# A change to a kernel

A Trainium2 kernel in raw Bass. Each change is traced through the code before it is run; then its result is given, and at the end why.

## The inputs

From the reference program:

~~~python
D_MODEL = 1024
BATCH = 1
SEQ = 1024
DEPTH = 1
DEC_BATCH = 8
DEC_SEQ = 8
PAST_LEN = 1024
PAGE_SIZE = 128
D_ATTN = D_MODEL // 2
D_SSM = D_MODEL - D_ATTN
H_A = 4
DV = D_ATTN // H_A
DQK = DV // 2
Q_BLOCK = 128
SSM_CH = 16
SSM_GROUPS = D_SSM // SSM_CH
SSM_P = 64
PEER_HEADS = 8
PEER_KEYS = 128
PEER_EXPERTS = PEER_KEYS * PEER_KEYS
PEER_TOPK = 16
PEER_DKEY = 256
PEER_DHALF = PEER_DKEY // 2
PEER_BLOCK = 128
ALPHA = (2.0 * DEPTH) ** 0.25
BETA = (8.0 * DEPTH) ** -0.25
EPS = 1e-5
MASK_VALUE = -1e30
kernel_name = "hymba_diffattn_s5_peer_step"
~~~

The reference program's inputs, by name, type and shape:

~~~text
x_prompt: float32 [1, 1024, 1024]
x_sample: float32 [8, 8, 1024]
cache_k: float32 [1, 80, 128, 4, 2, 64]
cache_v: float32 [1, 80, 128, 4, 128]
state_ssm_re: float32 [1, 8, 32, 64]
state_ssm_im: float32 [1, 8, 32, 64]
page_table: int32 [8, 8]
w_in: float32 [1, 1024, 2048]
lambda_q1: float32 [1, 64]
lambda_k1: float32 [1, 64]
lambda_q2: float32 [1, 64]
lambda_k2: float32 [1, 64]
attn_subln_g: float32 [1, 128]
ssm_lambda_re: float32 [1, 32, 64]
ssm_lambda_im: float32 [1, 32, 64]
ssm_log_dt: float32 [1, 32]
ssm_b_re: float32 [1, 32, 64, 16]
ssm_b_im: float32 [1, 32, 64, 16]
ssm_c_re: float32 [1, 32, 16, 64]
ssm_c_im: float32 [1, 32, 16, 64]
ssm_d: float32 [1, 32, 16]
ssm_w_glu: float32 [1, 512, 512]
ssm_b_glu: float32 [1, 512]
w_out: float32 [1, 1024, 1024]
ln1_g: float32 [1, 1024]
ln1_b: float32 [1, 1024]
peer_w_q: float32 [1, 1024, 2048]
peer_q_g: float32 [1, 256]
peer_sub_keys: float32 [1, 8, 2, 128, 128]
peer_u: float32 [1, 16384, 1024]
peer_v: float32 [1, 16384, 1024]
ln2_g: float32 [1, 1024]
ln2_b: float32 [1, 1024]
~~~

## The kernel

This version passes the check below. Parts that the changes do not touch are left out, as marked.

~~~python
# ... lines 1 to 3 stand in the diff
import concourse.bass as bass
from concourse import mybir
from concourse.alu_op_type import AluOpType as ALU
F32 = mybir.dt.float32
I32 = mybir.dt.int32
U32 = mybir.dt.uint32
ACT = mybir.ActivationFunctionType
X = mybir.AxisListType.X
P = 128
DM = 1024
KC = DM // P
SEQ = 1024
NT = SEQ // P
DB, DS = 8, 8
SR = DB * DS
TR = SEQ + SR
DA = 512
H = 4
DQ = 64
DV = 128
G, C, SP_ = 32, 16, 64
GP = G // 2
L = 8
NCH = SEQ // L
NC = NCH + DB
PAST = 1024
PG = 8
EH = 8
TOP = 16
NK = EH * TOP
NKEY = 128
EPS = 1e-5
ALPHA = 2.0 ** 0.25
LAM_INIT = 0.8 - 0.6 * math.exp(0.0)
SLOPE = [2.0 ** (-8.0 * (h + 1) / H) for h in range(H)]
QSCALE = [DQ ** -0.5 / s for s in SLOPE]
MASKED = -1e34
LOW = -3.0e38
WB = SEQ - P
RING = 6
# ... lines 44 to 49 left out
        self.eng, self.sem, self.n = eng, sem, 0
# ... lines 51 to 57 left out
def build(nc, a, o):
    with ExitStack() as top:
# ... lines 60 to 62 left out
        def sem(name):
            if name not in sems:
                sems[name] = top.enter_context(nc.semaphore(name))
            return sems[name]
        ident = sb("ident", [P, P])
        kT = sb("kT", [P, H, TR])
        vrows = sb("vrows", [P, NT + 1, DA])
        neglam = sb("neglam", [P, 1])
        UV = sb("UV", [P, RING, 2 * DM])
        D = sb("D", [P, RING, SR])
# ... lines 73 to 78 left out
        bias = sb("bias", [P, SEQ + DS])
        subg = sb("subg", [P, DV])
        gk = sb("gk", [P, 2])
        id2 = sb("id2", [P, SR])
        small = sb("small", [P, 64])
# ... lines 84 to 101 left out
        bg = sb("bg", [P, 4])
        lamw = sb("lamw", [P, DQ])
        lams = sb("lams", [P, 4])
        psum = top.enter_context(nc.psum_tensor("psum", [P, 8, 512], F32))
        bank = [psum[:, i, :] for i in range(8)]
        scr_q = nc.dram_tensor("scr_q", (P, H, TR), F32, kind="Internal").ap()
        scr_s = nc.dram_tensor("scr_s", (P, H, TR), F32, kind="Internal").ap()
        scr_u = nc.dram_tensor("scr_u", (G, C, L, NC), F32, kind="Internal").ap()
# ... lines 110 to 122 left out
        w_tmp = cut(uvf, 2048, KC, DM)
# ... lines 124 to 126 left out
        kst = cut(home, 6656, 4, 256)
        tAB = cut(lngf, 0, 4, 8 * NCH)
        sS = vrows[:, 2:4, :].rearrange("p t n -> p (t n)").rearrange("p (q n) -> p q n", q=4)
        gate = vrows[:, 4:6, :].rearrange("p t n -> p (t n)").rearrange("p (q n) -> p q n", q=4)
        wg = cut(lngf, 2048, 4, DA)
        CP = zx[:, :].rearrange("p (n i m c) -> p n i m c", n=2, i=GP, m=L + 1)
# ... lines 133 to 138 left out
        BB = cut(zz, 1328, 2, GP, C)
# ... lines 140 to 145 left out
        T = bigA.rearrange("p (g c) -> p g c", g=G)
        W = zy[:, 0:2 * GP * P].rearrange("p (i n c) -> p i n c", i=GP, n=2)
        HP = zy[:, :].rearrange("p (n i c) -> p n i c", n=2, i=GP)
        K0 = tAB[0:C, :, :].rearrange("c a b -> c (a b)").rearrange("c (g m d) -> c g m d", g=G, m=L)
        V = kT[:, :, :].rearrange("p h t -> p (h t)").rearrange("p (n i c) -> p n i c", n=2, i=GP)
        U = vrows[:, :, :].rearrange("p t n -> p (t n)")[:, 0:G * NC].rearrange("p (g n) -> p g n", g=G)
        tA, tB = (tAB[:, 2 * n:2 * n + 2, :].rearrange("p a b -> p (a b)") for n in range(2))
        w_out = cut(home, 0, KC, DM)
# ... lines 154 to 165 left out
        E = zy[:, 0:2 * SEQ]
        keysT = cut(zy, 2048, 2 * EH, NKEY)
        qTh = cut(zy, 4096, 2, P)
        aT = cut(zz, 0, KC, P)
        qT = cut(zz, 1024, H, P)
        oT = qT
        sT = cut(zz, 1536, 4, P)
# ... lines 173 to 178 left out
        Kst = wq[:, :, :, :].rearrange("p s k n -> p s (k n)").rearrange("p s (g n) -> p s g n", n=DA)
        Ef = E
        Om = E[:, SEQ + 16:SEQ + 16 + DA]
# ... lines 182 to 190 stand in the diff
        vs_rows = o[7].rearrange("d b t h v -> (d b t) (h v)")
        def glu_block(b):
            return (32 * b, 32) if b < 4 else (NCH, DB)
        def w_slot(i):
            slot = wq[:, i % 3, :, :] if i % 3 < 2 else UV[:, RING - 1, :].rearrange("p (k n) -> p k n", k=KC)
# ... lines 196 to 203 left out
        def sp_startup(sp):
            def w_load(i):
                if i >= 3:
                    sp.wait_ge(sem("z_ps"), W_END[i - 3])
                slot, name, _ = w_slot(i)
                sp.dma_start(slot, a["w_in"][BLOCKS[i]]).then_inc(sem(name), 16)
# ... lines 210 to 212 left out
            for half in range(2):
                k4 = slice(4 * half, 4 * half + 4)
                sp.dma_start(w_slot(0)[0][:, k4, :], a["w_in"][BLOCKS[0]][:, k4, :]).then_inc(sem(f"first{half}"), 16)
                sp.dma_start(xTc[0][:, k4, :], a["x_T"][:, 1024 * half:1024 * half + 1024].rearrange("p (k n) -> p k n", k=4))\
                  .then_inc(sem(f"first{half}"), 16)
            x_load(1)
            x_load(2)
            w_load(1)
            w_load(2)
            for n in range(12):
                q, c = divmod(n, 3)
                t0, cols = CHUNK[c]
# ... lines 225 to 241 stand in the diff
                sp.wait_ge(sem("z_ev"), Q0 + n - 12 + 1)
                sp.dma_start(scr_q[:, h, t0:t0 + cols], st[:, n % 3, 0:cols]).then_inc(sem(f"st_out{n % 3}"), 16)
# ... lines 244 to 249 stand in the diff
            for s in range(3):
                sp.wait_ge(sem(f"st_out{s}"), 128)
            sp.wait_ge(sem("ss_hs"), 1)
            sp.dma_start(qT, scr_q[:, :, 0:P]).then_inc(sem("q_in"), 16)
# ... lines 254 to 257 left out
            sp.dma_start(wg, a["ssm_w_glu"]).then_inc(sem("wg_in"), 16)
            sp.wait_ge(sem("y_out"), 256)
# ... lines 260 to 266 stand in the diff
                sp.dma_start(k_rows[t * P:t * P + P, 256 * blk:256 * blk + 256], kst[:, n, :]).then_inc(sem("k_first"), 16)
            for q in range(4):
                src = scr_y[8 * q:8 * q + 8, :, :, :].rearrange("g c j n -> (g c) j n")
                sp.dma_start(yT1[:, q, :, :], src[:, :, 32:NC]).then_inc(sem("yT1_in"), 16)
            sp.dma_start(x1[:, 0, :], a["x_all"][0:P, :]).then_inc(sem("xin"), 16)
# ... lines 272 to 278 stand in the diff
                sp.dma_start(o[4 + n].rearrange("d b (i g) p -> (d b i) (g p)", g=2), hout[0:GP, n, :])\
                  .then_inc(sem("h_out"), 16)
                sp.dma_start(o[8 + n].rearrange("d b (i g) p -> (d b i) (g p)", g=2), hout[:, 2 + n, :])\
                  .then_inc(sem("h_out"), 16)
            for n in range(4):
                blk, t = divmod(n, 2)
# ... lines 285 to 293 stand in the diff
        def pe_startup(pe):
            def ring(n):
                if n >= 4:
                    pe.wait_ge(sem("z_ev"), n - 3)
                return bank[n % 4]
            def columns(n, i, q, c):
# ... lines 300 to 312 left out
                last.then_inc(sem("z_ps"), 1)
            def rows(n, i, t):
                slot, name, value = w_slot(i)
                pe.wait_ge(sem(name), value)
                out = ring(n)
                x = x_columns(t * P, P)
                for k in range(KC):
                    last = pe.matmul(out[:, 0:256], x[:, k, :], slot[:, k, :], start=k == 0, stop=k == KC - 1)
                last.then_inc(sem("z_ps"), 1)
            def k_columns(n):
                pe.wait_ge(sem("z_ev"), K_0 + n + 1)
                if n < 2:
                    pe.wait_ge(sem("ss_y"), GP // 3 + 1)
                else:
                    pe.wait_ge(sem("k_Tcopied"), n - 1)
                for c in range(2):
                    last = pe.transpose(bank[4 + n % 2][:, c * P:c * P + P], kst[:, n, c * P:(c + 1) * P], ident[:, :])
                last.then_inc(sem("k_T"), 1)
            for n in range(12):
                columns(U0 + n, n // 6, n // 3, n % 3)
            pe.wait_ge(sem("ident"), 1)
            pe.wait_ge(sem("ss_BP"), 1)
            for r in range(8):
                if r >= 2:
                    pe.wait_ge(sem("ss_Wcopied"), r - 1)
                for q in range(4):
                    n, i = divmod(4 * r + q, GP)
# ... lines 340 to 361 stand in the diff
                for n in range(2):
                    for s in range(2):
# ... lines 364 to 393 stand in the diff
                        pe.transpose(bank[6][0:GP, m * P:(m + 1) * P], s1[:, 20 + m, :], ident[:, :])
# ... lines 395 to 405 stand in the diff
                pe.wait_ge(sem("wg_in"), 16)
                pe.wait_ge(sem("yT0_in"), 64)
            if b == 1:
                pe.wait_ge(sem("yT1_in"), 64)
# ... lines 410 to 420 stand in the diff
        def pe_unit(pe, i):
            blk, t = divmod(i, 7)
            t += 2
            r = rows_of(t)
            pe.wait_ge(sem(f"w3_in{blk % 2}"), 16 * (blk // 2 + 1))
            if i in (0, 1):
                pe.wait_ge(sem("z_ev"), G0 + 20)
                pe.wait_ge(sem("gl_mul"), 20)
            elif i < 16:
                pe.wait_ge(sem("k_Tcopied"), 4 + i - 1)
# ... lines 431 to 442 left out
        def act_startup(act):
# ... lines 444 to 455 left out
            act.activation(lams[:, 2:4], lams[:, 0:2], ACT.Exp).then_inc(sem("lam_exp"), 1)
            act.wait_ge(sem("ss_arg"), 1)
            act.activation(s1[:, 5, :], s1[:, 4, :], ACT.Exp).then_inc(sem("ss_mag"), 1)
            act.wait_ge(sem("ss_arg"), 2)
            act.activation(s1[:, 8, :], s1[:, 7, :], ACT.Sin)
            act.activation(s1[:, 9, :], s1[:, 7, :], ACT.Sin, scale=0.5).then_inc(sem("ss_sin"), 1)
            def evict(n, u, scale):
                q, c = divmod(u % 12, 3)
                cols = CHUNK[c][1]
                act.wait_ge(sem("z_ps"), n + 1)
                if u >= 3:
                    act.wait_ge(sem(f"st_out{u % 3}"), 16 * (u // 3))
                if u < 12:
                    ins = act.activation(st[:, u % 3, 0:cols].rearrange("p (j n) -> p j n", j=L),
                                         bank[n % 4][:, 0:cols].rearrange("p (n j) -> p j n", j=L), ACT.Copy)
                else:
                    ins = act.activation(st[:, u % 3, 0:cols], bank[n % 4][:, 0:cols], ACT.Copy, scale=scale)
                ins.then_inc(sem("z_ev"), 1)
            for u in range(12):
                evict(U0 + u, u, 1.0)
            for r in range(8):
                act.wait_ge(sem("ss_Wps"), r + 1)
# ... lines 478 to 493 stand in the diff
                for q in range(2):
                    last = act.activation(U[:, 6 * r:6 * r + 2 * n, :].rearrange("p (i s) c -> p i s c", s=2)[:, :, q, :],
                                          bank[(4, 6)[r % 2] + q][:, 0:n * NC].rearrange("p (i c) -> p i c", i=n),
                                          ACT.Gelu)
                last.then_inc(sem("ss_y"), 1)
# ... lines 499 to 510 stand in the diff
                act.wait_ge(sem("z_ps"), V_0 + n + 1)
                act.activation(vrows[:, t, 256 * blk:256 * blk + 256], bank[(V_0 + n) % 4][:, 0:256], ACT.Copy)\
                   .then_inc(sem("z_ev"), 1)
        def act_glu(act, b):
            nn = glu_block(b)[1]
            if b == 0:
# ... lines 517 to 526 stand in the diff
            act.wait_ge(sem("gl_mul"), 4 * b + 4)
            act.dma_start(scr_s[:, :, L * n0:L * (n0 + nn)], sS[:, :, 0:L * nn]).then_inc(sem("s_out"), 16)
        def act_unit(act, i):
            blk, t = divmod(i, 7)
# ... lines 531 to 546 left out
            act.activation(row, src, ACT.Copy).then_inc(sem("r_ev"), 1)
            act.wait_ge(sem("r_ev"), i + 1)
            act.dma_start(dst[:, 256 * (blk % 2):256 * (blk % 2) + 256], row).then_inc(sem(name), 16)
        def dve_startup(dve, step):
# ... lines 551 to 567 left out
            for n in range(2):
                step(dve.tensor_tensor_reduce(out=lamw[:, :], in0=lamv[:, 2 * n, :], in1=lamv[:, 2 * n + 1, :],
                                              scale=1.0, scalar=0.0, op0=ALU.mult, op1=ALU.add,
                                              accum_out=lams[:, n:n + 1]))
# ... lines 572 to 635 left out
            dve.sem_inc(sem("ss_CP"), 1)
# ... lines 637 to 664 left out
                last.then_inc(sem("ss_Kcopied"), 1)
            dve.wait_ge(sem("ss_Kcopied"), 4)
            dve.wait_ge(sem("ident"), 1)
# ... lines 668 to 671 left out
            dve.sem_inc(sem("ss_K0"), 1)
# ... lines 673 to 675 left out
            dve.wait_ge(sem("T_in"), 16 * L)
            dve.wait_ge(sem("ss_Vcopied"), GP)
# ... lines 678 to 707 left out
            dve.sem_inc(sem("ss_HP"), 1)
# ... lines 709 to 718 left out
            dve.sem_inc(sem("ss_hs"), 1)
            dve_constants(dve, step)
            dve.sem_inc(sem("tAB_free"), 1)
# ... lines 722 to 725 left out
            for n in range(4):
                blk, t = divmod(n, 2)
                dve.wait_ge(sem("k_T"), n + 1)
# ... lines 729 to 741 stand in the diff
            tmp = lngf[:, 0:SEQ]
            step(dve.tensor_scalar(tmp, bias[:, 0:SEQ], 0.0, MASKED, ALU.is_gt, ALU.mult))
            step(dve.tensor_tensor(bias[:, 0:SEQ], bias[:, 0:SEQ], tmp, ALU.add))
            step(dve.tensor_tensor(id2[:, :], ident[:, 0:SR], ident[:, SR:P], ALU.add))
# ... lines 746 to 756 left out
            step(dve.tensor_scalar(headm[:, :], iot[:, 0:H], hf, None, ALU.is_equal))
            step(dve.tensor_scalar(slope, headm[:, 0:1], SLOPE[0], None, ALU.mult))
            for h in range(1, H):
                step(dve.scalar_tensor_tensor(out=slope, in0=headm[:, h:h + 1], scalar=SLOPE[h], in1=slope,
                                              op0=ALU.mult, op1=ALU.add))
            step(dve.memset(sel[:, :], 0.0))
# ... lines 763 to 768 stand in the diff
                dve.wait_ge(sem("z_ev"), G0 + 4 * b + q + 1)
                if q == 0 and b:
                    dve.wait_ge(sem("s_out"), 16 * b)
                    dve.wait_ge(sem("sT_copied"), 1)
                if b == 0 and q == 0:
                    dve.wait_ge(sem("y_out"), 256)
                last = dve.tensor_tensor(sS[:, q, 0:L * nn].rearrange("p (n j) -> p j n", j=L),
                                         y_block(q, n0, nn),
                                         gate[:, q, 0:L * nn].rearrange("p (j n) -> p j n", j=L), ALU.mult)
                last.then_inc(sem("gl_mul"), 1)
            if b == 0:
                dve.wait_ge(sem("gl_mul"), 4)
                dve.tensor_copy(sT, sS[:, :, 0:P]).then_inc(sem("sT_copied"), 1)
        def dve_unit_columns(dve, i):
            blk, t = divmod(i, 7)
# ... lines 784 to 786 left out
            dve.tensor_copy(kT[:, 2 * blk:2 * blk + 2, t * P:t * P + r],
                            bank[(1, 3)[i % 2]][:, 0:256].rearrange("p (h t) -> p h t", h=2)[:, :, :r])\
               .then_inc(sem("k_Tcopied"), 1)
# ... lines 790 to 794 left out
        def wait(eng, name, value):
            if value > 0:
                eng.wait_ge(sem(name), value)
# ... lines 798 to 814 left out
        def sp_pages(sp, b, kind, half):
            for pg in range(4 * half, 4 * half + 4):
                page = sp.value_load(pages[0:1, PG * b + pg:PG * b + pg + 1], min_val=0, max_val=ku.shape[0] - 1)
                src, dst, name = (ku, Kst[:, pg // 4, pg % 4, :], f"s_K{half}") if kind == "k" else \
                    (vu, vrows[:, pg, :], "s_V")
                sp.dma_start(dst, src[bass.ds(page, 1), :, :].rearrange("g t n -> (g t) n")).then_inc(sem(name), 16)
        def sp_front(sp, t):
            wait(sp, "h_ready", 2 * t)
            rows = rows_of(t)
            sp.dma_start(qT[:, :, :rows], scr_q[:, :, t * P:t * P + rows]).then_inc(sem("q_in"), 16)
            sp.dma_start(sT[:, :, :rows], scr_s[:, :, t * P:t * P + rows]).then_inc(sem("sT_in"), 16)
            if t == NT:
                wait(sp, "pages_in", 16)
                wait(sp, "q_ps", EH * NT)
# ... lines 829 to 844 stand in the diff
        def sp_heads(sp, t):
            for e in range(EH):
                wait(sp, "q_ps", 8 * t + e - 1)
                if t == 0 and e < 2:
                    wait(sp, "z_ps", W_END[6 + e])
# ... lines 850 to 858 left out
        def sp_rest(sp):
# ... lines 860 to 869 left out
            sp.dma_start(w_out, a["w_out"][0].rearrange("(k p) n -> p k n", p=P)).then_inc(sem("w_out_in"), 16)
# ... lines 871 to 879 left out
        def pool_gather(pool, t, k):
# ... lines 881 to 886 left out
            pool.indirect_dma_start(out=UV[:, n % RING, :], out_offset=None, in_=table,
                                    in_offset=bass.IndirectOffsetOnAxis(ap=icur[:, t % 2, column(t, k):column(t, k) + 1], axis=0))\
# ... lines 889 to 897 stand in the diff
            if h == 0:
                wait(pe, "sc_ready", EH * t)
            wait(pe, "aT_ready", 4 * t + h)
# ... lines 901 to 906 left out
            last.then_inc(sem("scores"), 1)
        def pe_map_columns(pe, t, h):
            wait(pe, "map_ready", 4 * t + h + 1)
# ... lines 910 to 912 left out
            last.then_inc(sem("aT_ps"), 1)
        def pe_values(pe, t, h):
            wait(pe, "aT_ready", 4 * t + h + 1)
# ... lines 916 to 918 left out
            last.then_inc(sem("o_ready"), 1)
# ... lines 920 to 927 left out
                last.then_inc(sem("s_KTps"), 1)
# ... lines 929 to 956 left out
        def pe_sample_sum(pe, b):
            wait(pe, "s_Om", b + 1)
            pe.matmul(bank[4][0:64, :], sel[:, 56 - DS * b:120 - DS * b], Om,
                      start=b == 0, stop=b == DB - 1).then_inc(sem("s_acc"), 1)
        def pe_output(pe, t, r):
            rows = rows_of(t)
            if r == 3:
                wait(pe, "on_ready", t + 1)
                for h in range(H):
                    last = pe.transpose(bank[5][:, h * P:h * P + rows], Ef[:rows, h * P:(h + 1) * P], ident[:rows, :rows])
                last.then_inc(sem("oT_ps"), 1)
            if r in (5, 6):
                wait(pe, "oT_ready", t + 1)
                if t:
# ... lines 971 to 984 stand in the diff
                for k in range(KC):
                    last = pe.transpose(bank[2 + k // 4][:, k % 4 * P:k % 4 * P + rows], x1[:rows, t % 2, k * P:(k + 1) * P],
                                        ident[:rows, :rows])
                last.then_inc(sem("x1T_ps"), 1)
        def pe_head(pe, t, e, r):
# ... lines 990 to 1004 left out
            if r == 4:
                wait(pe, "sc_ready", n)
                wait(pe, "qT_ready", n + 1)
                wait(pe, "keys_ready", 1)
                for c in range(2):
                    last = pe.matmul(bank[0][:rows, c * NKEY:(c + 1) * NKEY], qTh[:, c, :rows], keysT[:, 2 * order(t)[e] + c, :],
# ... lines 1011 to 1023 stand in the diff
                        pe_values(pe, t, h)
            else:
                b, r = divmod(f, ST)
                if 1 <= b <= DB and r == 2:
                    pe_sample_values(pe, b - 1)
                if 1 <= b <= DB and r == 4:
# ... lines 1030 to 1042 left out
        def pe_expert(pe, t, k):
# ... lines 1044 to 1048 left out
            for e in range(2):
                for r in range(2):
                    q = 64 * (e ^ r)
                    ins = pe.matmul(bank[6 + r][q:q + 64, :], D[64 * r:64 * r + 64, n % RING, :],
# ... lines 1053 to 1055 left out
        def act_attention(act, t, h, r):
            nk = P * (t + 1)
            if r == 4:
                wait(act, "max_ready", 4 * t + h + 1)
                for c in range(2):
                    last = act.activation(Ef[:, c * nk:(c + 1) * nk], Ef[:, c * nk:(c + 1) * nk], ACT.Exp,
                                          bias=small[:, 2 + c:3 + c], accum_out=small[:, 4 + c:5 + c])
                last.then_inc(sem("exp_ready"), 1)
# ... lines 1064 to 1068 left out
                last.then_inc(sem("aT_ready"), 1)
        def act_sample(act, b, r):
# ... lines 1071 to 1077 left out
            if 1 <= b <= DB and r == 0:
                wait(act, "s_max", b)
                act.activation(Ef[:, 0:SEQ + DS], Ef[:, 0:SEQ + DS], ACT.Exp, bias=small[:, 2:3],
                               accum_out=small[:, 4:5]).then_inc(sem("s_exp"), 1)
# ... lines 1082 to 1100 left out
        def act_head(act, t, e, r):
            n = EH * t + e
            rows = rows_of(t)
            if r == 1:
# ... lines 1105 to 1108 left out
                act.activation(qh[:rows, :], bank[4][:rows, 0:2 * NKEY], ACT.Copy).then_inc(sem("q_copied"), 1)
# ... lines 1110 to 1113 left out
            if r == 5:
                wait(act, "sc_ps", n + 1)
                wait(act, "topk_done", n - 1)
                act.activation(sc[:rows, e % 2, :], bank[0][:rows, 0:2 * NKEY], ACT.Copy).then_inc(sem("sc_ready"), 1)
        def act_combine(act, t, g, r):
            rows = rows_of(t)
            p0, p1 = groups(t)[g]
            if r == 1:
                wait(act, "qs_ready", 3 * t + g + 1)
                act.activation(small[:rows, 40 + p0:40 + p1], small[:rows, 32 + p0:32 + p1], ACT.Sqrt).then_inc(sem("qr_ready"), 1)
            if r == 3:
                wait(act, "lg_ready", 3 * t + g + 1)
# ... lines 1126 to 1139 stand in the diff
            for e, r in heads_at(t, f):
                act_head(act, t, e, r)
            if t == 0 and f - 1 in GLU_AT:
                act_glu(act, 1 + GLU_AT.index(f - 1))
            if t == 0 and f - 4 in GLU_AT:
                act_glu_store(act, 1 + GLU_AT.index(f - 4))
# ... lines 1146 to 1167 left out
        def dve_attention(dve, step, t, h, r):
            nk = P * (t + 1)
            if r in (2, 3):
# ... lines 1171 to 1173 left out
                step(dve.tensor_tensor_reduce(out=Ef[:, c * nk:(c + 1) * nk], in0=S2(c, nk), in1=bias[:, SEQ - nk:SEQ],
                                              scale=SLOPE[h], scalar=LOW, op0=ALU.add, op1=ALU.max,
                                              accum_out=small[:, c:c + 1]))
                if c:
                    dve.tensor_scalar(small[:, 2:4], small[:, 0:2], -1.0, None, ALU.mult).then_inc(sem("max_ready"), 1)
# ... lines 1179 to 1185 left out
                                         op0=ALU.mult, op1=ALU.add).then_inc(sem("map_ready"), 1)
# ... lines 1187 to 1236 left out
        def dve_output(dve, step, t, r):
# ... lines 1238 to 1268 left out
            if r in (10, 11, 12):
                ins = layer_norm(dve, step, x, rows, 0, bn, mv, 16, "var_ready", "sd_ready", t + 1, r - 10)
# ... lines 1271 to 1294 left out
        def dve_combine(dve, step, t, g, r):
# ... lines 1296 to 1300 left out
            scale = small[:rows, 40 + p0:40 + p1]
# ... lines 1302 to 1329 left out
            if r == 4:
                step(dve.scalar_tensor_tensor(out=key[:rows, cols], in0=key[:rows, cols], scalar=float(NKEY), in1=pf[:rows, cols],
                                              op0=ALU.mult, op1=ALU.add))
# ... lines 1333 to 1335 left out
                step(dve.reciprocal(top, top))
                step(dve.tensor_tensor(gates, gates, wide(top), ALU.mult))
# ... lines 1338 to 1349 stand in the diff
                dve_sample(dve, step, *divmod(f, ST))
            dve_output(dve, step, t, f - base(t))
            for e, r in heads_at(t, f):
                dve_head(dve, step, t, e, r)
            if t == 0 and f - 3 in GLU_AT:
# ... lines 1355 to 1364 left out
        def dve_sum(dve, step, t):
# ... lines 1366 to 1369 left out
            for e in range(2):
                for d, r in halves:
                    q = 64 * (e ^ r)
                    out = x[64 * d:64 * d + 64, 512 * e:512 * e + 512]
                    scale = ALPHA if t < NT or r == 0 else 1.0
                    step(dve.scalar_tensor_tensor(out=out, in0=out, scalar=scale, in1=bank[6 + r][q:q + 64, :],
                                                  op0=ALU.mult, op1=ALU.add))
            dve.sem_inc(sem("sum_read"), 1)
        def dve_finish(dve, step, t, part):
            ins = layer_norm(dve, step, x1[:, t % 2, :], rows_of(t), 2, bn2, mv2, 18, "var2_ready", "sd2_ready", t + 1, part)
            if part == 2:
                ins.then_inc(sem("y_ready"), 1)
# ... lines 1382 to 1388 stand in the diff
            return [(e, f - heads_from(t, e)) for e in range(EH) if 0 <= f - heads_from(t, e) < 10]
        def combine_at(t, g):
# ... lines 1391 to 1394 left out
        def fronts(t, k):
            own = [(t, lead(t) + k)]
# ... lines 1397 to 1403 stand in the diff
            return next((i for i in range(28) if t == 0 and unit_at(i) + later == k), None)
        with nc.Block() as block:
# ... lines 1406 to 1423 left out
            def _(pool):
                pool.memset(ident[:, :], 0.0).then_inc(sem("id0"), 1)
                pool.wait_ge(sem("id0"), 1)
                pool.affine_select(out=ident[:, :], in_=ident[:, :], compare_op=ALU.not_equal, fill=1.0,
                                   base=0, pattern=[[-1, P]], channel_multiplier=1).then_inc(sem("ident"), 1)
# ... lines 1429 to 1433 left out
                pool.memset(T, 0.0).then_inc(sem("T_zero"), 1)
# ... lines 1435 to 1525 left out
    arrays, ins = {}, {}
    for n in _INS:
        arrays[f"in_{n}"] = data[n]
        ins[n] = nc.dram_tensor(f"in_{n}", data[n].shape, _mybir.dt.from_np(data[n].dtype), kind="ExternalInput").ap()
# ... lines 1530 to 1534 left out
~~~

## The check

Each version is built for the chip and then run in the instruction-level simulator with its race detector on. The run must end, and the outputs must be finite and agree with the reference within bounds. A version can fail by a data race, a semaphore race, a deadlock, NaN or inf, wrong values, a read of memory that it has not written, or a refusal by the build. The simulator fills memory that was never written with NaN and refuses most reads of bytes that still belong to an earlier tile.

## Change 1, to the kernel above

~~~diff
--- before.py
+++ after.py
@@ -1,3 +1,4 @@
+import itertools
 import math
 from contextlib import ExitStack
 import numpy as np
@@ -182,9 +183,10 @@
         BLOCKS = [6, 7, 0, 1, 2, 3, 4, 5]
         U0, Q0, K_0, V_0, G0 = 0, 12, 24, 28, 32
         W_END = [6, 12, 18, 24, 26, 28, 30, 32]
-        GLU_BANKS = ((1, 3, 6, 7), (6, 7, 6, 7)) + 3 * ((1, 2, 3, 1),)
         def glu_bank(n):
-            return GLU_BANKS[n // 4][n % 4]
+            return ((3, 5) if n < 4 else (1, 3))[n % 4 // 2]
+        def glu_out(n):
+            return bank[glu_bank(n)][:, 256 * (n % 2):256 * (n % 2) + 256]
         k_rows = o[2].rearrange("d b t h c q -> (d b t) (h c q)")
         v_rows = o[3].rearrange("d b t h v -> (d b t) (h v)")
         ks_rows = o[6].rearrange("d b t h c q -> (d b t) (h c q)")
@@ -225,17 +227,18 @@
                 sp.wait_ge(sem("z_ev"), U0 + n + 1)
                 sp.dma_start(scr_u[8 * q:8 * q + 8, :, :, t0 // L:(t0 + cols) // L].rearrange("g c j n -> (g c) j n"),
                              st[:, n % 3, 0:cols].rearrange("p (j n) -> p j n", j=L)).then_inc(sem(f"st_out{n % 3}"), 16)
+                if c == 2:
+                    for s in range(3):
+                        sp.wait_ge(sem(f"st_out{s}"), 16 * q + 16)
+                    for j in range(L):
+                        sp.dma_start(U[C * (L - 1 - j):C * (L - j), 8 * q:8 * q + 8, :],
+                                     scr_u[8 * q:8 * q + 8, :, j, :].rearrange("g c n -> c g n")).then_inc(sem("U_in"), 16)
             w_load(3)
-            for s in range(3):
-                sp.wait_ge(sem(f"st_out{s}"), 64)
-            for j in range(4):
-                U_load(sp, j)
             w_load(4)
             sp.wait_ge(sem("ss_K0"), 1)
             sp.wait_ge(sem("T_zero"), 1)
-            for j in range(L):
-                sp.dma_start(T[C * (L - 1 - j):C * (L - j), :, C * j:P],
-                             K0[:, :, 0:L - j, :].rearrange("c g m d -> c g (m d)")).then_inc(sem("T_in"), 16)
+            for j in range(0, L, 2):
+                T_load(sp, j)
             for n in range(12, 24):
                 h, c = divmod(n - 12, 3)
                 t0, cols = CHUNK[c]
@@ -244,6 +247,7 @@
                 if n == 18:
                     w_load(5)
             w_load(6)
+            w_load(7)
             sp.wait_ge(sem("ss_y"), 3)
             for j in range(L):
                 y_store(sp, j, 0)
@@ -260,7 +264,6 @@
             for q in range(4):
                 src = scr_y[8 * q:8 * q + 8, :, :, :].rearrange("g c j n -> (g c) j n")
                 sp.dma_start(yT0[:, q, :, :], src[:, :, 0:32]).then_inc(sem("yT0_in"), 16)
-            w_load(7)
             for n in range(4):
                 blk, t = divmod(n, 2)
                 sp.wait_ge(sem("z_ev"), K_0 + n + 1)
@@ -272,7 +275,10 @@
             sp.wait_ge(sem("tAB_free"), 1)
             for n, name in enumerate(("ln1_g", "ln1_b")):
                 sp.dma_start(lng[:, n, :], a[name][0, :].partition_broadcast(P)).then_inc(sem("ln1_in"), 16)
-            sp.dma_start(w_tmp, a["w_out"][0].rearrange("(k p) n -> p k n", p=P)).then_inc(sem("w_tmp_in"), 16)
+            for half in (1, 0):
+                sp.dma_start(w_tmp[:, 4 * half:4 * half + 4, :],
+                             a["w_out"][0, 512 * half:512 * half + 512, :].rearrange("(k p) n -> p k n", p=P))\
+                  .then_inc(sem(f"w_tmp_in{half}"), 16)
             sp.dma_start(keysT, a["peer_keys"]).then_inc(sem("keys_in"), 16)
             sp.wait_ge(sem("ss_hout"), 1)
             for n in range(2):
@@ -285,9 +291,9 @@
                 sp.wait_ge(sem("z_ev"), V_0 + n + 1)
                 sp.dma_start(v_rows[t * P:t * P + P, 256 * blk:256 * blk + 256], vrows[:, t, 256 * blk:256 * blk + 256])\
                   .then_inc(sem("v_out"), 16)
-        def U_load(eng, j):
-            eng.dma_start(U[C * (L - 1 - j):C * (L - j), :, :], scr_u[:, :, j, :].rearrange("g c n -> c g n"))\
-               .then_inc(sem("U_in"), 16)
+        def T_load(eng, j):
+            eng.dma_start(T[C * (L - 1 - j):C * (L - j), :, C * j:P],
+                          K0[:, :, 0:L - j, :].rearrange("c g m d -> c g (m d)")).then_inc(sem("T_in"), 16)
         def y_store(eng, j, half):
             gs = slice(0, 18) if half == 0 else slice(18, G)
             eng.dma_start(scr_y[gs, :, j, :].rearrange("g c n -> c g n"), U[C * j:C * j + C, gs, :]).then_inc(sem("y_out"), 16)
@@ -340,22 +346,20 @@
                     last = pe.transpose(bank[4 + r % 2][:, q * P:(q + 1) * P],
                                         BP[:, n, i, :, :].rearrange("p j c -> p (j c)"), ident[:, :])
                 last.then_inc(sem("ss_Wps"), 1)
-            pe.wait_ge(sem("ss_CP"), 1)
-            for r in range(4):
+            def k_round(r):
                 if r == 1:
-                    pe.wait_ge(sem("ss_Wcopied"), 8)
+                    pe.wait_ge(sem("ss_Vcopied"), GP)
                 if r >= 2:
                     pe.wait_ge(sem("ss_Kcopied"), r - 1)
-                for g in range(8 * r, 8 * r + 8):
-                    i, s = g // 2, g % 2 * 64
-                    for n in range(2):
-                        last = pe.matmul(bank[(6, 4)[r % 2] + g % 2][0:C, i % 4 * P:(i % 4 + 1) * P],
-                                         BB[s:s + 64, n, i, :],
-                                         CP[s:s + 64, n, i, 0:L, :].rearrange("p m c -> p (m c)"),
-                                         start=n == 0, stop=n == 1)
+                for i, n, b in itertools.product(range(4 * r, 4 * r + 4), range(2), range(2)):
+                    s = 64 * b
+                    last = pe.matmul(bank[(6, 4)[r % 2] + b][0:C, i % 4 * P:(i % 4 + 1) * P], BB[s:s + 64, n, i, :],
+                                     CP[s:s + 64, n, i, 0:L, :].rearrange("p m c -> p (m c)"), start=n == 0, stop=n == 1)
                 last.then_inc(sem("ss_Kps"), 1)
-            pe.wait_ge(sem("U_in"), 16 * L)
-            pe.wait_ge(sem("ss_Kcopied"), 4)
+            pe.wait_ge(sem("ss_CP"), 1)
+            k_round(0)
+            pe.wait_ge(sem("U_in"), 64 * L)
+            pe.wait_ge(sem("ss_Wcopied"), 8)
             for i in range(GP):
                 if i >= 2:
                     pe.wait_ge(sem("ss_Vcopied"), i - 1)
@@ -364,30 +368,33 @@
                         last = pe.matmul(bank[4 + i % 2][64 * s:64 * s + 64, n * NC:(n + 1) * NC],
                                          W[:, i, n, 64 * s:64 * s + 64], U[:, 2 * i + s, :], start=True, stop=True)
                 last.then_inc(sem("ss_Vps"), 1)
+            for r in range(1, 4):
+                k_round(r)
             for n in range(12):
                 columns(Q0 + n, 2 + n // 6, n // 3, n % 3)
+            for n in range(4):
+                rows(K_0 + n, 4 + n // 2, n % 2)
             pe.wait_ge(sem("T_in"), 16 * L)
+            pe.wait_ge(sem("ss_Kcopied"), 4)
             pe.wait_ge(sem("ss_HP"), 1)
-            for g in range(G):
-                i, s = g // 2, g % 2 * 64
+            for i in range(GP):
                 r, q = divmod(i, 3)
-                if q == 0 and s == 0:
+                if q == 0:
                     pe.wait_ge(sem("ss_Vcopied"), GP)
                     if r >= 2:
                         pe.wait_ge(sem("ss_y"), r - 1)
-                out = bank[(4, 6)[r % 2] + g % 2][:, q * NC:(q + 1) * NC]
-                pe.matmul(out, T[:, g, :], U[:, g, :], start=True, stop=False)
-                for n in range(2):
-                    last = pe.matmul(out, CP[s:s + 64, n, i, 1:L + 1, :].rearrange("p m c -> p (m c)"),
+                out = [bank[(4, 6)[r % 2] + b][:, q * NC:(q + 1) * NC] for b in range(2)]
+                for b in range(2):
+                    pe.matmul(out[b], T[:, 2 * i + b, :], U[:, 2 * i + b, :], start=True, stop=False)
+                for n, b in itertools.product(range(2), range(2)):
+                    s = 64 * b
+                    last = pe.matmul(out[b], CP[s:s + 64, n, i, 1:L + 1, :].rearrange("p m c -> p (m c)"),
                                      HP[s:s + 64, n, i, :], start=False, stop=n == 1)
-                if s and (q == 2 or g == G - 1):
+                if q == 2 or i == GP - 1:
                     last.then_inc(sem("ss_yps"), 1)
             for n in range(4):
-                blk, t = divmod(n, 2)
-                rows(K_0 + n, 4 + blk, t)
-                if n:
-                    k_columns(n - 1)
-                else:
+                rows(V_0 + n, 6 + n // 2, n % 2)
+                if n == 0:
                     pe.wait_ge(sem("ss_hs"), 1)
                     pe.wait_ge(sem("ss_y"), GP // 3 + 1)
                     for m in range(2):
@@ -395,11 +402,7 @@
                     for m in range(2):
                         last = pe.transpose(bank[7][:, m * P:(m + 1) * P], tB[:, m * P:(m + 1) * P], ident[:, :])
                     last.then_inc(sem("ss_hps"), 1)
-            for n in range(4):
-                blk, t = divmod(n, 2)
-                rows(V_0 + n, 6 + blk, t)
-                if n == 0:
-                    k_columns(3)
+                k_columns(n)
         def pe_glu(pe, b):
             if b == 0:
                 pe.wait_ge(sem("ss_hout"), 1)
@@ -410,11 +413,11 @@
             n0, nn = glu_block(b)
             for q in range(4):
                 n = G0 + 4 * b + q
-                used = [m for m in range(4 * b + q) if glu_bank(m) == glu_bank(4 * b + q)]
+                used = [m for m in range(4 * b) if glu_bank(m) == glu_bank(4 * b + q)]
                 if used:
                     pe.wait_ge(sem("z_ev"), G0 + used[-1] + 1)
                 for k in range(4):
-                    last = pe.matmul(bank[glu_bank(4 * b + q)][:, 0:L * nn], wg[:, k, q * P:(q + 1) * P],
+                    last = pe.matmul(glu_out(4 * b + q)[:, 0:L * nn], wg[:, k, q * P:(q + 1) * P],
                                      y_block(k, n0, nn),
                                      start=k == 0, stop=k == 3)
                 last.then_inc(sem("z_ps"), 1)
@@ -478,16 +481,22 @@
                 n, i = divmod(4 * r, GP)
                 act.activation(W[:, i:i + 4, n, :], bank[4 + r % 2][:, :].rearrange("p (q c) -> p q c", q=4), ACT.Copy)\
                    .then_inc(sem("ss_Wcopied"), 1)
-            for s in range(3):
-                act.wait_ge(sem(f"st_out{s}"), 64)
-            for j in range(4, L):
-                U_load(act, j)
             for i in range(GP):
                 act.wait_ge(sem("ss_Vps"), i + 1)
                 act.activation(V[:, :, i, :], bank[4 + i % 2][:, 0:2 * NC].rearrange("p (n c) -> p n c", n=2),
                                ACT.Copy).then_inc(sem("ss_Vcopied"), 1)
+            act.wait_ge(sem("ss_K0"), 1)
+            act.wait_ge(sem("T_zero"), 1)
+            for j in range(1, L, 2):
+                T_load(act, j)
             for u in range(12, 24):
                 evict(Q0 + u - 12, u, QSCALE[(u - 12) // 3])
+            for n in range(4):
+                act.wait_ge(sem("z_ps"), K_0 + n + 1)
+                if n == 0:
+                    for s in range(3):
+                        act.wait_ge(sem(f"st_out{s}"), 128)
+                act.activation(kst[:, n, :], bank[(K_0 + n) % 4][:, 0:256], ACT.Copy).then_inc(sem("z_ev"), 1)
             for r in range(GP // 3 + 1):
                 act.wait_ge(sem("ss_yps"), r + 1)
                 n = min(3, GP - 3 * r)
@@ -499,12 +508,6 @@
             act.wait_ge(sem("ss_y"), GP // 3 + 1)
             for j in range(4, L):
                 y_store(act, j, 1)
-            for n in range(4):
-                act.wait_ge(sem("z_ps"), K_0 + n + 1)
-                if n == 0:
-                    for s in range(3):
-                        act.wait_ge(sem(f"st_out{s}"), 128)
-                act.activation(kst[:, n, :], bank[(K_0 + n) % 4][:, 0:256], ACT.Copy).then_inc(sem("z_ev"), 1)
             act.wait_ge(sem("y_out"), 256)
             for n in range(4):
                 blk, t = divmod(n, 2)
@@ -517,10 +520,10 @@
                 act.wait_ge(sem("bg_in"), 16)
             for q in range(4):
                 n = 4 * b + q
-                act.wait_ge(sem("z_ps"), G0 + n + 1)
+                act.wait_ge(sem("z_ps"), G0 + n - n % 2 + 2)
                 if b:
                     act.wait_ge(sem("gl_mul"), n - 3)
-                act.activation(gate[:, q, 0:L * nn], bank[glu_bank(n)][:, 0:L * nn], ACT.Sigmoid, bias=bg[:, q:q + 1])\
+                act.activation(gate[:, q, 0:L * nn], glu_out(n)[:, 0:L * nn], ACT.Sigmoid, bias=bg[:, q:q + 1])\
                    .then_inc(sem("z_ev"), 1)
         def act_glu_store(act, b):
             n0, nn = glu_block(b)
@@ -729,13 +732,6 @@
                 dve.tensor_copy(kT[:, 2 * blk:2 * blk + 2, t * P:t * P + P],
                                 bank[4 + n % 2][:, 0:256].rearrange("p (h t) -> p h t", h=2))\
                    .then_inc(sem("k_Tcopied"), 1)
-            dve.wait_ge(sem("keys_in"), 16)
-            for c in range(2):
-                ins = dve.tensor_scalar(keysT.rearrange("p (e c) n -> p c e n", c=2)[:, c, :, :],
-                                        keysT.rearrange("p (e c) n -> p c e n", c=2)[:, c, :, :],
-                                        gk[:, c:c + 1], None, ALU.mult)
-            step(ins)
-            dve.sem_inc(sem("keys_ready"), 1)
             dve.wait_ge(sem("h_out"), 64)
         def dve_constants(dve, step):
             dve.wait_ge(sem("gain_in"), 32)
@@ -763,6 +759,73 @@
             step(dve.tensor_scalar(spare, spare, 64.0, None, ALU.mult))
             step(dve.tensor_tensor(spare, spare, q, ALU.add))
             step(dve.tensor_scalar(sel[:, 56:56 + DS], iot[:, 0:DS], spare, None, ALU.is_equal))
+        def dve_keys(dve, step):
+            dve.wait_ge(sem("keys_in"), 16)
+            for c in range(2):
+                ins = dve.tensor_scalar(keysT.rearrange("p (e c) n -> p c e n", c=2)[:, c, :, :],
+                                        keysT.rearrange("p (e c) n -> p c e n", c=2)[:, c, :, :],
+                                        gk[:, c:c + 1], None, ALU.mult)
+            step(ins)
+            dve.sem_inc(sem("keys_ready"), 1)
+        def first_scores(h, c):
+            return bank[c][:, P * h:P * h + P]
+        def first_sums(h, n, m):
+            o_ = (0, 24, 32, 40)[h] + n
+            return small[:, o_:o_ + m]
+        def first_map(h, c):
+            return Ef[:, 256 * h + P * c:256 * h + P * c + P]
+        def pe_first(pe):
+            pe.wait_ge(sem("q_in"), 16)
+            pe.wait_ge(sem("z_ev"), G0)
+            pe.wait_ge(sem("k_Tcopied"), 4)
+            for h in range(H):
+                for c in range(2):
+                    last = pe.matmul(first_scores(h, c), qT[64 * c:64 * c + 64, h, :],
+                                     kT[64 * c:64 * c + 64, h, 0:P], start=True, stop=True)
+            last.then_inc(sem("scores"), 4)
+            pe_glu(pe, 0)
+            for h in range(H):
+                pe.wait_ge(sem("map_ready"), h + 1)
+                last = pe.transpose(bank[2][:, h * P:(h + 1) * P], first_map(h, 1), ident[:, :])
+            last.then_inc(sem("aT_ps"), 4)
+            pe.wait_ge(sem("aT_ready"), 4)
+            for h in range(H):
+                last = pe.matmul(bank[4][:, h * DV:(h + 1) * DV], aT[:, h, :], vrows[:, 0, h * DV:(h + 1) * DV],
+                                 start=True, stop=True)
+            last.then_inc(sem("o_ready"), 4)
+            pe.wait_ge(sem("sT_copied"), 1)
+            pe.wait_ge(sem("w_tmp_in1"), 16)
+            for e in range(2):
+                for k in range(4, KC):
+                    pe.matmul(bank[e], sT[:, k - 4, :], w_tmp[:, k, 512 * e:512 * e + 512], start=k == 4, stop=False)
+        def act_first(act):
+            for h in range(H):
+                act.wait_ge(sem("max_ready"), h + 1)
+                for c in range(2):
+                    last = act.activation(first_map(h, c), first_map(h, c), ACT.Exp, bias=first_sums(h, 2 + c, 1),
+                                          accum_out=first_sums(h, 4 + c, 1))
+                last.then_inc(sem("exp_ready"), 1)
+            act_glu(act, 0)
+            act.wait_ge(sem("aT_ps"), 4)
+            act.activation(aT[:, 0:H, :].rearrange("p k t -> p (k t)"), bank[2], ACT.Copy).then_inc(sem("aT_ready"), 4)
+            act_glu_store(act, 0)
+        def dve_first(dve, step):
+            for h in range(H):
+                if h == 0:
+                    dve.wait_ge(sem("scores"), 4)
+                for c in range(2):
+                    step(dve.tensor_tensor_reduce(out=first_map(h, c), in0=first_scores(h, c),
+                                                  in1=bias[:, SEQ - P:SEQ], scale=SLOPE[h], scalar=LOW, op0=ALU.add,
+                                                  op1=ALU.max, accum_out=first_sums(h, c, 1)))
+                dve.tensor_scalar(first_sums(h, 2, 2), first_sums(h, 0, 2), -1.0, None, ALU.mult).then_inc(sem("max_ready"), 1)
+            for h in range(H):
+                dve.wait_ge(sem("exp_ready"), h + 1)
+                step(dve.reciprocal(first_sums(h, 6, 2), first_sums(h, 4, 2)))
+                step(dve.tensor_scalar(first_sums(h, 7, 1), first_sums(h, 7, 1), neglam[:, 0:1], None, ALU.mult))
+                step(dve.tensor_scalar(first_map(h, 0), first_map(h, 0), first_sums(h, 6, 1), None, ALU.mult))
+                dve.scalar_tensor_tensor(out=first_map(h, 1), in0=first_map(h, 1), scalar=first_sums(h, 7, 1),
+                                         in1=first_map(h, 0), op0=ALU.mult, op1=ALU.add).then_inc(sem("map_ready"), 1)
+            dve_glu(dve, 0)
         def dve_glu(dve, b):
             n0, nn = glu_block(b)
             for q in range(4):
@@ -829,16 +892,21 @@
                 sp_pages(sp, 0, "k", 0)
                 sp_pages(sp, 0, "k", 1)
                 for b in range(DB):
+                    if 0 < b < DB - 1:
+                        wait(sp, "s_KTps", 8 * b + 4)
+                        sp_pages(sp, b + 1, "k", 0)
                     wait(sp, "s_O", b)
                     sp_pages(sp, b, "v", 0)
                     sp_pages(sp, b, "v", 1)
                     if b == 0:
                         wait(sp, "topk_done", EH * NT)
                     sp.dma_start(vnew, vrows[DS * b:DS * b + DS, NT, :]).then_inc(sem("vnew_in"), 16)
+                    if b == 0:
+                        wait(sp, "s_KTps", 4)
+                        sp_pages(sp, 1, "k", 0)
                     if b < DB - 1:
-                        for half in range(2):
-                            wait(sp, "s_KTps", 8 * b + 4 * half + 4)
-                            sp_pages(sp, b + 1, "k", half)
+                        wait(sp, "s_KTps", 8 * b + 8)
+                        sp_pages(sp, b + 1, "k", 1)
                 wait(sp, "s_KTps", 8 * DB)
             wait(sp, "y_out3", 16 * (t - 1))
             sp.dma_start(x1[:, t % 2, :], a["x_all"][t * P:(t + 1) * P, :]).then_inc(sem("xin"), 16)
@@ -889,9 +957,6 @@
                 .then_inc(sem(f"uv_in{n % RING}"), 16)
         def pe_scores(pe, t, h):
             wait(pe, "q_in", 16 * t + 16)
-            if t == 0 and h == 0:
-                wait(pe, "z_ev", G0)
-                wait(pe, "k_Tcopied", 4)
             if t == 2 and h == 0:
                 wait(pe, "k_Tcopied", 2 * (NT + 1))
                 wait(pe, "r_ev", 28)
@@ -971,14 +1036,13 @@
                     wait(pe, "sT_in", 16 * t)
                     wait(pe, "w_out_in", 16)
                 else:
-                    wait(pe, "sT_copied", 1)
-                    wait(pe, "w_tmp_in", 16)
+                    wait(pe, "w_tmp_in0", 16)
                 e = r - 5
                 wo = w_out if t else w_tmp
-                for k in range(KC):
+                for k in range(KC if t else 4):
                     cols = (oT if k < 4 else sT)[:, k % 4, :rows]
                     last = pe.matmul(bank[e][:rows, :], cols, wo[:, k, 512 * e:512 * e + 512],
-                                     start=k == 0, stop=k == KC - 1)
+                                     start=t > 0 and k == 0, stop=k == (KC if t else 4) - 1)
                 last.then_inc(sem("h_ready"), 1)
             if r == 13:
                 wait(pe, "x1_ready", t + 1)
@@ -1011,13 +1075,14 @@
                                      start=True, stop=True)
                 last.then_inc(sem("sc_ps"), 1)
         def pe_front(pe, t, f):
-            if t < NT:
+            if t == 0:
+                if f == 0:
+                    pe_first(pe)
+            elif t < NT:
                 h, r = divmod(f, AT)
                 if h < H:
                     if r == 0:
                         pe_scores(pe, t, h)
-                        if t == 0 and h == 0:
-                            pe_glu(pe, 0)
                     if r == 8:
                         pe_map_columns(pe, t, h)
                     if r == 10:
@@ -1126,14 +1191,13 @@
                 act.activation(gcur[:rows, t % 2, TOP * p0:TOP * p1].rearrange("p (e k) -> p e k", k=TOP), best[:rows, p0:p1, :],
                                ACT.Exp).then_inc(sem("ex_ready"), 1)
         def act_front(act, t, f):
-            if t < NT:
+            if t == 0:
+                if f == 0:
+                    act_first(act)
+            elif t < NT:
                 h, r = divmod(f, AT)
                 if h < H:
                     act_attention(act, t, h, r)
-                    if t == 0 and f == 5:
-                        act_glu(act, 0)
-                    if t == 0 and f == 9:
-                        act_glu_store(act, 0)
             else:
                 act_sample(act, *divmod(f, ST))
             act_output(act, t, f - base(t))
@@ -1338,12 +1402,15 @@
                 step(dve.tensor_copy(icur[:rows, t % 2, cols], key[:rows, cols]))
                 dve.sem_inc(sem("cur_ready"), 1)
         def dve_front(dve, step, t, f):
-            if t < NT:
+            if t == 0:
+                if f == 0:
+                    dve_first(dve, step)
+                if f == base(0) + 5:
+                    dve_keys(dve, step)
+            elif t < NT:
                 h, r = divmod(f, AT)
                 if h < H:
                     dve_attention(dve, step, t, h, r)
-                    if t == 0 and f == 8:
-                        dve_glu(dve, 0)
             else:
                 if f == 0:
                     dve_sample_setup(dve, step)
@@ -1382,7 +1449,7 @@
         AT = 12
         ST = 6
         def base(t):
-            return 4 * AT if t < NT else ST * DB + 6
+            return (4 * AT if t else 0) if t < NT else ST * DB + 6
         def heads_from(t, e):
             return base(t) + 15 + (5 if t < NT else 4) * e + (4 if t == 0 and e else 0)
         def heads_at(t, f):
@@ -1397,7 +1464,7 @@
             if t == 0:
                 own = [(0, lead(0) + 2 * k), (0, lead(0) + 2 * k + 1)] if k < TWICE else [(0, lead(0) + TWICE + k)]
             return own + [(t + 1, k - NK + lead(t + 1))] if t < NT and k >= NK - lead(t + 1) else own
-        GLU_AT = [base(0) + 7, base(0) + 20, base(0) + 28, base(0) + 33]
+        GLU_AT = [base(0) + 20, base(0) + 28, base(0) + 33, base(0) + 38]
         def unit_at(i):
             return 14 + 5 * i // 2
         def unit_at_step(t, k, later):
~~~

### Trace

1. Hunks in order.
- GLU banks: two halves per bank, banks 3/5 then 1/3.
- SP startup: U loads split by q (32 DMAs, `U_in`); T loads split between SP and ACT; `w_load(7)` moved up; `w_tmp` in halves (`w_tmp_in1`, `w_tmp_in0`).
- PE startup: K round 0, V loop, K rounds 1-3; K rows before the y loop; V rows with `k_columns(n)`.
- `pe_glu` waits and output; ACT order; `act_glu` pair wait.
- `dve_keys` moved.
- `pe_first`, `act_first`, `dve_first` replace tile 0's four-head pipeline.
- Sample K pages reordered.
- `pe_output` for t=0 uses half the chain; `base(0)` = 0; `GLU_AT` = 20, 28, 33, 38.

2. U loads. At n=2 (q=0), SP waits `st_out0..2 >= 16`, one store per slot. At q=3 it waits 64, four stores per slot. Each store of that q is therefore landed before `scr_u[8q:8q+8]` is read. Total is 4*8*16 = 512, and PE waits `64 * L` = 512. Only the full count is used, so sharing the semaphore among in-flight DMAs is harmless; the Trainium skill's DMA page warns only about intermediate values. Any early scratch use of `vrows` would be in lines left out.

3. K and V banks. Round 0 uses banks 6/7 while the W copies read 4/5. V loop uses 4/5 after `ss_Wcopied >= 8`. Round 1 (4/5) waits `ss_Vcopied >= 16`; round 2 (6/7) waits `ss_Kcopied >= 1`; round 3 (4/5) waits 2. The y loop starts on 4/5 after `ss_Kcopied >= 4`. Each reuse is covered.

4. Do interleaved accumulation groups clear each other? In `k_round`, order is (n=0,b=0), (0,1), (1,0), (1,1), with b selecting the bank. The PSUM page says a start clears bits of its own bank only. b=0 and b=1 are always in different banks, which also keeps the two row tiles apart. The y loop has `out[0]` and `out[1]` in different banks too. Closed.

5. T loads. SP takes j=0,2,4,6 and ACT 1,3,5,7; all eight give 128 = `16 * L`. Both queues wait `ss_K0` and `T_zero`. DVE reuses `tAB` only after `T_in` 128. ACT reaches its wait after the V copies; PE then runs rounds 1-3 and DVE copies, without needing ACT. No cycle.

6. `w_load(7)` waits `z_ps >= W_END[4]` = 26. The first two K rows supply 25 and 26; they need w4, loaded before, and `z_ev` 21 and 22, from Q evictions. Q stores precede this wait on SP, so it passes. Block 5 weights were loaded at n=18.

7. `kst` is now written before the y loop. ACT waits `st_out` 128 on each slot: 4 U stores plus 4 Q stores, all issued by SP before `w_load(6)`. Does `kst` overlap T or CP? `kst` is `home` 6656..7680. Where `st` and `bigA` lie is left out; the existing wait suggests `kst` shares bytes with `st`, which was already written while T was live. Nothing printed contradicts it. PE V row n=28 waits `z_ev` 25; `k_columns(2)` and `(3)` wait `k_Tcopied` 1 and 2. ACT's counts stay in order U, Q, K, V.

8. GLU. n=0,1 in bank 3 columns 0:256 and 256:512; n=2,3 in bank 5. L*nn is 256 or 64, which fits. ACT waits `G0 + n - n % 2 + 2`, so both halves are written before either is read. Block 1: n=6 waits `used` = [0,1], `z_ev` G0+2; n=4 on bank 1 has no wait. Who last read bank 1? DVE, at r=9, of the sum that the output projection e=1 writes at r=6. PE at r=13 waits `x1_ready`, which DVE derives from that sum, and GLU runs at 20. Bank 3 held x1T at r=13; PE's first head, from f=15, consumes the copied x1T, though those lines are left out. Block 2 n=8 waits on m=5, n=10 on m=7. Covered.

9. GLU timing. DVE block b at f 23, 31, 36, 41; ACT stores at 24, 32, 37, 42. Block 4 on ACT (f=39) needs `gl_mul` 13..16, from DVE at 36. DVE's `s_out >= 64` needs the store at 37. `pe_unit(0)` waits `gl_mul` 20; it is at k=14, with tile 0 fronts at two per k beyond `lead(0)`. `lead` is left out, but the first combine cannot precede about f=25, so f=38 comes earlier while doubling lasts.

10. `pe_first`. `z_ev >= 32` frees banks 0-3, `k_Tcopied >= 4` frees 4 and 5. Scores: c=0 rows 0-63 to bank 0, c=1 rows 64-127 to bank 1, so row tiles never share a bank. Maps occupy Ef 0..1023 of 2048; `keysT` starts at 2048. Sums occupy 0-7, 24-31, 32-39, 40-47; stats use 16-19 and combine uses 32-47 later. Whether a constant sits in 24-31 is not printed.

11. Handshake: PE scores (4), DVE four maxima, ACT exps, PE GLU without dependence on these, ACT sigmoids, DVE maps, PE transposes to bank 2, ACT copy, PE values to bank 4. DVE `dve_glu` then meets `z_ev` and gives `sT_copied`. No engine waits backwards. Dependent DVE operands follow `step`; `max_ready`, `exp_ready`, `map_ready` reach 4 by ones and `scores`, `aT_ps`, `aT_ready`, `o_ready` by 4, so tile 1's waits of 4t+h+1 start correctly. Is an increment of 4 on a compute instruction legal? The Trainium skill's overview lists compute semaphores as stepping by 1 and shows no larger one; a residual doubt about the build.

12. Split projection. PE writes sT terms k=4..7 into banks 0 and 1 with `start=k == 4`, after `map_ready >= 4`, which follows DVE's last read of the scores. `pe_output` adds k=0..3 with start False and stop at k=3. Between them PE writes bank 5 only (oT), after `on_ready`, which follows DVE's `z_ev` wait for GLU bank 5. The bits in banks 0/1 stay set, so the sum is complete. `w_tmp[4:8]` is covered by `w_tmp_in1`, `[0:4]` by `w_tmp_in0`. `w_tmp` is UV 2048..10240, below slot 5 where w5 lies.

13. Keys: `dve_keys` at f=5 gives `keys_ready`; PE first waits for it at head r=4, f=19. The gain `gk` is covered by the `gain_in` wait in `dve_constants`.

14. Sample pages. b=0: V0, K(1,0) after 4, K(1,1) after 8. b=1: K(2,0) after `s_KTps` 12, then V1, K(2,1) after 16. b=6: K(7,0) after 52, K(7,1) after 56. b=7: V only. Every page set is loaded once. PE's transposes of sample b need K(b) and values of b-1, both issued in SP's previous iteration; V(b) is needed only in block b+1. No cycle.

15. Riskiest access: the deferred accumulation into banks 0/1, closed by the `map_ready` waits and by bank 5 being the only intervening write. The remaining doubts (aliasing of `kst`, small columns 24-31, an increment of 4) rest on unprinted facts. No printed line gives a failure, so the forecast is a pass.

Verdict before the run: it passes the check (chance of passing: 75 in 100).

### Result

The version passed the check. It also gave the right result on a Trainium2 chip.

## Why change 1 passed

A near version failed with a data race:

~~~text
PsumBankConflict: PSUM bank conflict (core 0): PE WRITE(psum) and the earlier PE WRITE(psum) both use PSUM bank 0, partitions 0-31, and nothing orders them: the earlier instruction is PE instruction #525 and engine PE is only synchronized with PE instructions through #524. PSUM collision: two Tensor Engine matmuls from different row tiles (stationary operands at SBUF partitions 0 and 64, tiling mode 64x128) write the same PSUM bank quadrant (partitions 0-127 and 0-127) without ordering. The PE array runs different row tiles of one tiling mode concurrently; on trn2 this is NRT error 1004 (PSUM_COLLISION) at 4 or more fp32 columns per matmul and silently wrong sums at 1-2 columns.
[cut]
~~~

From that version to this one:

~~~diff
--- before.py
+++ after.py
@@ -768,6 +768,6 @@
             step(ins)
             dve.sem_inc(sem("keys_ready"), 1)
-        def first_scores(h):
-            return bank[h // 2][:, 256 * (h % 2):256 * (h % 2) + 256]
+        def first_scores(h, c):
+            return bank[c][:, P * h:P * h + P]
         def first_sums(h, n, m):
             o_ = (0, 24, 32, 40)[h] + n
@@ -781,7 +781,7 @@
             for h in range(H):
                 for c in range(2):
-                    last = pe.matmul(first_scores(h)[:, P * c:P * c + P], qT[64 * c:64 * c + 64, h, :],
+                    last = pe.matmul(first_scores(h, c), qT[64 * c:64 * c + 64, h, :],
                                      kT[64 * c:64 * c + 64, h, 0:P], start=True, stop=True)
-                last.then_inc(sem("scores"), 1)
+            last.then_inc(sem("scores"), 4)
             pe_glu(pe, 0)
             for h in range(H):
@@ -812,7 +812,8 @@
         def dve_first(dve, step):
             for h in range(H):
-                dve.wait_ge(sem("scores"), 2 * (h // 2) + 2)
+                if h == 0:
+                    dve.wait_ge(sem("scores"), 4)
                 for c in range(2):
-                    step(dve.tensor_tensor_reduce(out=first_map(h, c), in0=first_scores(h)[:, P * c:P * c + P],
+                    step(dve.tensor_tensor_reduce(out=first_map(h, c), in0=first_scores(h, c),
                                                   in1=bias[:, SEQ - P:SEQ], scale=SLOPE[h], scalar=LOW, op0=ALU.add,
                                                   op1=ALU.max, accum_out=first_sums(h, c, 1)))
~~~

The easiest place to break was the set of eight score matmuls in `pe_first`. For each head, c=0 contracts partitions 0-63 and c=1 contracts partitions 64-127, so the two are different row tiles of one tiling mode and nothing on the TensorEngine orders their writes. What keeps them apart is `return bank[c][:, P * h:P * h + P]`: every c=0 product goes to bank 0 and every c=1 product to bank 1, four heads of 128 columns filling each 512-column bank.

The near version used `bank[h // 2][:, 256 * (h % 2):256 * (h % 2) + 256]` and selected the half by `P * c`, so both row tiles of heads 0 and 1 wrote bank 0. Its message names exactly that: operands at partitions 0 and 64, tiling mode 64x128, bank 0. The pair is likely the first c=0 and c=1 matmuls.

The rule is in the message and in the PSUM page: two TensorEngine writes from different row tiles of one tiling mode must not share a bank and quadrant while unordered. Since each bank now holds all four heads, a reader of any head shares a bank with later writes. The single `last.then_inc(sem("scores"), 4)` and the wait for 4 before h == 0 keep VectorE out until all eight matmuls have finished.

The trace in hindsight. The forecast was right. Step 10 decided it: it stated that row tiles never share a bank, which is the property the near version lacked. Step 4 made the same check for the K and y loops.

Step 11 is incomplete where it says "`exp_ready`, `map_ready` reach 4 by ones and `scores`": it does not explain why VectorE must wait for the full count of 4 when each bank holds all four heads, but its counts are right.

The result settles the doubt over an increment of 4 on a compute instruction: build, simulator and chip accepted it. The pass also showed no fault from `kst` or small columns 24-31. Steps 7, 8, 9 and 10 rested partly on left-out lines.

To carry over. When matmuls whose operands start at partitions 0 and 64 are batched without waits, check that the bank index depends on the row tile, and that the reader waits for every write into the bank it reads.
